# A change to a kernel

A Trainium2 kernel in raw Bass for eight cores. Each change is traced through the code before it is run; then its result is given, and at the end why.

## The inputs

From the reference program:

~~~python
D_MODEL = 1024
BATCH = 8
SEQ = 4096
DEPTH = 1
D_MIX = 2 * D_MODEL
GMLP_WIDTH = D_MIX // 2
GMLP_HEAD_DIM = 128
GMLP_HEADS = GMLP_WIDTH // GMLP_HEAD_DIM
GMLP_CHUNK = 128
SSD_WIDTH = D_MIX - GMLP_WIDTH
SSD_HEAD_DIM = 64
SSD_HEADS = SSD_WIDTH // SSD_HEAD_DIM
SSD_GROUPS = 2
SSD_STATE = 128
SSD_CHUNK = 128
CONV_WIDTH = 5
CONV_CH = SSD_WIDTH + 2 * SSD_GROUPS * SSD_STATE
DT_MIN = 1e-3
DT_MAX = 1e-1
IN_COLS = 2 * GMLP_WIDTH + SSD_WIDTH + CONV_CH + 2 * SSD_HEADS
IN_SPLITS = [2 * GMLP_WIDTH, 2 * GMLP_WIDTH + SSD_WIDTH, 2 * GMLP_WIDTH + SSD_WIDTH + CONV_CH]
N_EGROUPS = 4
EXPERTS_PER_GROUP = 8
N_EXPERTS = N_EGROUPS * EXPERTS_PER_GROUP
TOP_K_IN_GROUP = 2
D_EXPERT = D_MODEL // 4
N_MOD = 6
EPS = 1e-6
kernel_name = 'hymba_gmlp_ssd_hiermoe_adaln_encoder'
def setup_inputs(seed: int = 0) -> dict:
    key = jax.random.key(seed)
    ks = jax.random.split(key, 32)
    nrm = jax.random.normal
    L = DEPTH
    def gain(k, shape):
        return 1.0 + 0.01 * nrm(k, shape, jnp.float32)
    def small(k, shape):
        return 0.01 * nrm(k, shape, jnp.float32)
    dt = jnp.exp(jax.random.uniform(ks[14], (L, SSD_HEADS)) * (math.log(DT_MAX) - math.log(DT_MIN)) + math.log(DT_MIN))
    dt_bias_f = dt + jnp.log(-jnp.expm1(-dt))
    dt2 = jnp.exp(jax.random.uniform(ks[15], (L, SSD_HEADS)) * (math.log(DT_MAX) - math.log(DT_MIN)) + math.log(DT_MIN))
    dt_bias_b = dt2 + jnp.log(-jnp.expm1(-dt2))
    return {
        'x': nrm(ks[0], (BATCH, SEQ, D_MODEL), jnp.float32),
        'c': nrm(ks[1], (BATCH, D_MODEL), jnp.float32),
        'w_ada': nrm(ks[2], (L, D_MODEL, N_MOD * D_MODEL), jnp.float32) * D_MODEL ** -0.5,
        'b_ada': small(ks[3], (L, N_MOD * D_MODEL)),
        'norm1_g': gain(ks[4], (L, D_MODEL)),
        'w_in': nrm(ks[5], (L, D_MODEL, IN_COLS), jnp.float32) * D_MODEL ** -0.5,
        'b_in': small(ks[6], (L, IN_COLS)),
        'gmlp_ln_g': gain(ks[7], (L, GMLP_WIDTH)),
        'gmlp_ln_b': small(ks[8], (L, GMLP_WIDTH)),
        'gmlp_w_s': nrm(ks[9], (L, GMLP_HEADS, GMLP_CHUNK, GMLP_CHUNK), jnp.float32) * GMLP_CHUNK ** -0.5,
        'gmlp_b_s': gain(ks[10], (L, GMLP_HEADS, GMLP_CHUNK)),
        'gmlp_out_g': gain(ks[11], (L, GMLP_WIDTH)),
        'conv_w': nrm(ks[12], (L, CONV_WIDTH, CONV_CH), jnp.float32) * CONV_WIDTH ** -0.5,
        'conv_b': small(ks[13], (L, CONV_CH)),
        'a_log_f': jnp.log(jax.random.uniform(ks[16], (L, SSD_HEADS), jnp.float32, 1.0, 16.0)),
        'a_log_b': jnp.log(jax.random.uniform(ks[17], (L, SSD_HEADS), jnp.float32, 1.0, 16.0)),
        'dt_bias_f': dt_bias_f,
        'dt_bias_b': dt_bias_b,
        'd_skip': gain(ks[18], (L, SSD_HEADS)),
        'ssd_norm_g': gain(ks[19], (L, SSD_WIDTH)),
        'w_out': nrm(ks[20], (L, D_MIX, D_MODEL), jnp.float32) * D_MIX ** -0.5,
        'norm2_g': gain(ks[21], (L, D_MODEL)),
        'w_router_g': nrm(ks[22], (L, D_MODEL, N_EGROUPS), jnp.float32) * D_MODEL ** -0.5,
        'b_router_g': small(ks[23], (L, N_EGROUPS)),
        'w_router_e': nrm(ks[24], (L, N_EGROUPS, D_MODEL, EXPERTS_PER_GROUP), jnp.float32) * D_MODEL ** -0.5,
        'b_router_e': small(ks[25], (L, N_EGROUPS, EXPERTS_PER_GROUP)),
        'w1': nrm(ks[26], (L, N_EXPERTS, D_MODEL, D_EXPERT), jnp.float32) * D_MODEL ** -0.5,
        'w3': nrm(ks[27], (L, N_EXPERTS, D_MODEL, D_EXPERT), jnp.float32) * D_MODEL ** -0.5,
        'w2': nrm(ks[28], (L, N_EXPERTS, D_EXPERT, D_MODEL), jnp.float32) * D_EXPERT ** -0.5,
        'final_g': gain(ks[29], (D_MODEL,)),
    }
~~~

## The kernel

This version passes the check below. Parts that the changes do not touch are left out, as marked.

~~~python
import contextlib
import numpy as np
import ml_dtypes
import concourse.bass as bass
import concourse.mybir as mybir
from concourse.bass_utils import run_bass_kernel_spmd
F32 = mybir.dt.float32
BF16 = mybir.dt.bfloat16
I32 = mybir.dt.int32
ALU = mybir.AluOpType
AF = mybir.ActivationFunctionType
AX = mybir.AxisListType
# ... lines 13 to 22 left out
        self.sem, self.n = sem, 0
    def up(self):
        self.n += 1
        return self.sem, 1
class Again:
    def __init__(self, sem, base, step):
        self.sem, self.base, self.step = sem, base, step
# ... lines 30 to 43 left out
def bcl(ap, shape):
    return ap.unsqueeze(2).to_broadcast(list(shape))
def bcm(ap, shape):
    return ap.unsqueeze(1).to_broadcast(list(shape))
def flat(t):
    return t[:].rearrange("p a b -> p (a b)")
def build_nc(S):
    TL, CPT = 512, 4
    NT, NCH = S // TL, S // 128
    NTL = (2 * S - 32) // 128 + 32
    LB = NCH - 1
# ... lines 55 to 66 left out
    w_in = din("w_in", [D, 4640])
# ... lines 68 to 103 left out
    P = Area(nc, lo, nc.sbuf_top)
    cbf = P.take("cbf_t", [128, 3 * 128 + 2 * 512], BF16)
    ident_bf, ones_bf, SL_bf = [cbf[:, i * 128:(i + 1) * 128] for i in range(3)]
    mk = [cbf[:, 384:896], cbf[:, 896:1408]]
    cf = P.take("cf_t", [128, 4, 128], F32)
    ident_f, ones_f, U_f, L_f = [cf[:, i, :] for i in range(4)]
# ... lines 110 to 120 left out
    E_F = P.take("E_F", [128, NCH, 16], F32)
    dec_F = P.take("dec_F", [128, NCH, 16], F32)
# ... lines 123 to 130 left out
    A = Area(nc, a0, a0 + 49664)
# ... lines 132 to 135 left out
    K = Area(nc, D0.hi, nc.sbuf_top)
    winx = A.take("winx", [128, 8, 1568], BF16)
    hT = [A.take("hT%d" % i, [128, 8, TL], BF16) for i in range(2)]
    xnb = [A.take("xnb%d" % i, [128, D], BF16) for i in range(4)]
# ... lines 140 to 144 left out
    pre = [D0.take("pre0", [128, 12, TL + 4], BF16), K.take("pre1", [128, 12, TL + 4], BF16), D2.take("pre2", [128, 12, TL + 4], BF16)]
    xs = [K.take("xs%d" % i, [128, 16, 64], BF16) for i in range(2)]
    Bt = [K.take("Bt%d" % i, [128, 256], BF16) for i in range(2)]
# ... lines 148 to 150 left out
    xw = K.take("xw", [128, 16, 64], BF16)
    cbk = [K.take("cbk%d" % i, [128, D], BF16) for i in range(2)]
    scT = [K.take("scT%d" % i, [128, 2, 128], BF16) for i in range(2)]
    dw = K.take("dw", [128, 9, CPT * 32], F32)
    E_B = K.take("E_B", [128, 3, CPT, 16], F32)
    W_B = K.take("W_B", [128, 3, CPT, 16], F32)
    dec_B = K.take("dec_B", [128, 3, CPT, 16], F32)
    sp = K.take("sp", [128, CPT, 2, 3, 16], BF16)
# ... lines 159 to 165 left out
    carry = K.take("carry", [128, 16, 64], F32)
# ... lines 167 to 209 left out
    ytm = K.take("ytm", [128, 16, 64], F32)
    xw2 = K.take("xw2", [128, 16, 64], BF16)
    cyf = K.take("cyf", [128, 16, 64], F32)
    cyb = [K.take("cyb%d" % i, [128, D], BF16) for i in range(2)]
    yTa = K.take("yTa", [128, 8, 128], BF16)
    yTb = [K.take("yTb%d" % i, [128, 8, 128], BF16) for i in range(2)]
# ... lines 216 to 244 left out
    PS = es.enter_context(nc.psum_tensor("PS", [128, 8 * 512], F32))
    def bk(b, n=1):
        return PS[:, b * 512:(b + n) * 512]
# ... lines 248 to 251 left out
    p_xT, p_md, p_pj, p_cv, p_raw, p_cs, p_ct, p_gt = [sem("p_" + i) for i in "xT md pj cv raw cs ct gt".split()]
    p_bs, p_xs, p_E, p_y, p_yo, p_S, p_fin = [sem("p_" + i) for i in "bs xs E y yo S fin".split()]
    a_c, a_sq, a_ev, a_cv, a_sc, a_E, a_cb, a_sp, a_dx, a_dg = [sem("a_" + i) for i in "c sq ev cv sc E cb sp dx dg".split()]
    v_q, v_ab, v_md, v_xn, v_hT, v_ed, v_raw, v_na, v_da, v_w, v_sp, v_ct, v_gt = \
        [sem("v_" + i) for i in "q ab md xn hT ed raw na da w sp ct gt".split()]
    v_xs, v_xw, v_y, v_yo, v_ca, v_g, v_jb = [sem("v_" + i) for i in "xs xw y yo ca g jb".split()]
    g_ms = sem("g_ms")
    d_c, d_c2, d_sel, d_tok, d_modr, d_cs, d_z, d_wc = [sem("d_" + i) for i in "c c2 sel tok modr cs z wc".split()]
    d_x, d_ada, d_wx, d_jb, d_wo = sems("d_x", 4), sems("d_ada", 6), sems("d_wx", 3), sems("d_jb", 2), sems("d_wo", 2)
# ... lines 261 to 268 left out
    JL = [STEPS[k] for k in sorted(STEPS)]
    JN = {j: i for i, j in enumerate(JL)}
    FIN = {1: 0, 4: 1, 5: 2, 6: 3}
    def sl_of(s):
        return slice(2 + (3 - s) * 128, 2 + (4 - s) * 128)
    def pe_backward(e):
        e.wait_ge(d_c, 96)
        e.wait_ge(v_xn, 4)
        for kp in range(4):
            pb = bk(kp).bitcast(BF16)
            for k2 in range(2):
                for c4 in range(4):
                    k = kp * 2 + k2
                    ins = e.transpose(out=pb[:, k2 * 512 + c4 * 128:k2 * 512 + (c4 + 1) * 128], in_=xnb[c4][:, k * 128:(k + 1) * 128],
                                      identity=ident_bf)
# ... lines 284 to 317 left out
        def emat(i, q):
            n, s = i // 4, i % 4
            if q == 0:
                e.wait_ge(v_gt, n + 1)
            e.wait_ge(d_RR[q], 16 * (i + 1))
            for d in range(2):
                if q > 0:
                    e.wait_ge(a_E, 8 * i + 2 * (q - 1) + d + 1)
                elif s > 0:
                    e.wait_ge(a_E, 8 * (i - 1) + 6 + d + 1)
                e.matmul(bk(2 + d), lhsT=gT[n % 2][:, (3 - s) * 2 + d, :], rhs=RR[:, d, q * 512:(q + 1) * 512], start=True, stop=False)
                e.matmul(bk(2 + d), lhsT=ident_bf, rhs=mk[d], start=False, stop=True).then_inc(p_E, 1)
        def ymat(i):
            n, s = i // 4, i % 4
            pr, sl = pre[n % 3], sl_of(s)
            e.wait_ge(v_g, 2 * i + 2)
            if i < LB:
                e.wait_ge(v_ca, i + 1)
            for j in range(8):
                e.matmul(bk(6, 2)[:, j * 128:(j + 1) * 128], lhsT=pr[:, j, sl], rhs=Ddiag[:, j, :], start=True, stop=False)
                for h in (2 * j, 2 * j + 1):
# ... lines 339 to 451 stand in the diff
                    if p + 1 < NT:
                        e.wait_ge(v_hT, 8 * (p + 1) + 8)
                    elif n >= 0:
                        e.wait_ge(a_sc, i + 1)
                    pb = bk(5).bitcast(BF16)
                    for c4 in range(4):
                        for d in range(2):
                            ins = e.transpose(out=pb[0:48, (c4 * 2 + d) * 128:(c4 * 2 + d + 1) * 128], in_=gp[:, c4, d].rearrange("p a h -> p (a h)"),
                                              identity=ident_bf)
                    ins.then_inc(p_gt, 1)
                if g == 8 and p in FIN:
                    e.wait_ge(v_jb, JN["row", FIN[p], 7] + 1)
                    if n >= 0:
                        e.wait_ge(v_ca, i + 1)
# ... lines 466 to 473 left out
    def act_backward(e):
# ... lines 475 to 478 left out
        def square(n, s):
            e.wait_ge(d_x[s], 16 * (n + 1))
            if 4 * n + s > 0:
                e.wait_ge(a_sq, 4 * n + s)
            e.activation(out=junk[:], in_=xin[s][:], func=AF.Square, accum_out=st[n % 2][:, s:s + 1]).then_inc(a_sq, 1)
# ... lines 484 to 501 left out
        def expo(i, q):
            for d in range(2):
                e.wait_ge(p_E, 8 * i + 2 * q + d + 1)
                if d == 0 and q == 0 and i >= 2:
                    e.wait_ge(p_y, i - 1)
                if d == 1 and i >= 1 and q % 2 == 0:
                    e.wait_ge(v_g, 2 * (i - 1) + q // 2 + 1)
                o = Ef[i % 2] if d == 0 else Eb
                e.activation(out=o[:, q * 4:(q + 1) * 4, :].rearrange("p h l -> p (h l)"), in_=bk(2 + d), func=AF.Exp).then_inc(a_E, 1)
        for p in range(NT + 2):
            n = p - 2
            for s in range(4):
                i = 4 * n + s
                if n >= 0:
                    e.wait_ge(p_bs, i + 1)
                    if i >= 2:
                        e.wait_ge(v_g, 2 * i - 2)
                    e.activation(out=flat(scT[i % 2]), in_=bk(5)[:, 256:512], func=AF.Copy)
                    if i >= 2:
                        e.wait_ge(p_S, i - 1)
                        e.wait_ge(d_B[i % 2], 16 * (i // 2))
                    e.activation(out=Bt[i % 2][:], in_=bk(5).bitcast(BF16)[:, 0:256], func=AF.Copy).then_inc(a_sc, 1)
                    expo(i, 0)
# ... lines 525 to 545 stand in the diff
                    e.activation(out=dw[:, 2, :], in_=dw[:, 2, :], func=AF.Exp).then_inc(a_sp, 1)
                    e.wait_ge(a_sp, 2 * p + 1)
                    e.activation(out=dw[:, 2, :], in_=dw[:, 2, :], func=AF.Ln, bias=1.0, scale=1.0).then_inc(a_sp, 1)
                if p < NT and s == 1:
                    t0 = 4 * (NT - 1 - p)
                    cs4, tot4 = [dw[:, k, :].rearrange("p (c h) -> p c h", h=32) for k in (4, 5)]
                    e.wait_ge(v_w, p + 1)
                    e.activation(out=dw[:, 7, :], in_=dw[:, 1, :], func=AF.Ln)
                    e.activation(out=dw[:, 6, :], in_=dw[:, 6, :], func=AF.Exp)
                    e.activation(out=dec_F[:, t0:t0 + 4, :], in_=tot4[:, :, 0:16], func=AF.Exp)
# ... lines 556 to 561 stand in the diff
                    e.wait_ge(p_cv, 12 * (p - 1) + g + 1)
                    e.activation(out=pre[(p - 1) % 3][:, j, 2:2 + TL], in_=bk(g % 4), func=AF.Silu, bias=convb_t[:, j:j + 1],
                                 scale=1.0).then_inc(a_cv, 1)
# ... lines 565 to 582 left out
    def dve_backward(v, Q):
# ... lines 584 to 597 left out
        def hTev(n, kp, bank):
            v.wait_ge(p_xT, 4 * n + kp + 1)
            if n >= 2 and kp == 0:
                v.wait_ge(d_hT[n % 2], 64 * (n // 2))
            for k2 in range(2):
                k = 2 * kp + k2
                v.tensor_scalar(out=hT[n % 2][:, k, :], in0=bk(bank).bitcast(BF16)[:, k2 * 512:(k2 + 1) * 512], scalar1=G1[:, k:k + 1],
                                scalar2=modc[:, k:k + 1], op0=ALU.mult, op1=ALU.add).then_inc(v_hT, 1)
# ... lines 606 to 629 left out
        for kp in range(4):
# ... lines 631 to 656 left out
        def dt_tail(p, s):
            t0 = 4 * (NT - 1 - p)
            if s == 0:
                v.wait_ge(v_raw, p + 1)
                if p > 0:
                    v.wait_ge(a_dx, p)
                v.tensor_scalar(out=m_, in0=dt_, scalar1=0.0, scalar2=None, op0=ALU.max).then_inc(*Q.up())
                v.wait_ge(Q.sem, Q.n)
                v.scalar_tensor_tensor(out=na, in0=m_, scalar=-2.0, in1=dt_, op0=ALU.mult, op1=ALU.add).then_inc(v_na, 1)
            if s == 2:
                v.wait_ge(a_dx, p + 1)
                v.tensor_tensor(out=W_F[:, t0:t0 + 4, :], in0=v3(w_)[:, :, 0:16], in1=v3(dt_)[:, :, 0:16], op=ALU.mult).then_inc(*Q.up())
                v.tensor_tensor(out=W_B[:, p % 3], in0=v3(w_)[:, :, 16:32], in1=v3(dt_)[:, :, 16:32], op=ALU.mult).then_inc(*Q.up())
                v.tensor_tensor(out=g_, in0=g_, in1=cs, op=ALU.subtract).then_inc(*Q.up())
                r4 = r_.rearrange("p (c d h) -> p c d h", d=2, h=16)
                for src, tile in ((cs, sp), (g_, gp)):
                    s4 = src.rearrange("p (c d h) -> p c d h", d=2, h=16)
                    v.wait_ge(Q.sem, Q.n)
                    v.tensor_copy(out=tile[:, :, :, 0, :], in_=s4).then_inc(*Q.up())
                    v.wait_ge(Q.sem, Q.n)
                    v.tensor_tensor(out=r4, in0=s4, in1=tile[:, :, :, 0, :], op=ALU.subtract).then_inc(*Q.up())
                    v.wait_ge(Q.sem, Q.n)
                    v.tensor_copy(out=tile[:, :, :, 1, :], in_=r4).then_inc(*Q.up())
                    v.wait_ge(Q.sem, Q.n)
                    v.tensor_tensor(out=tile[:, :, :, 2, :], in0=r4, in1=tile[:, :, :, 1, :], op=ALU.subtract).then_inc(
                        *(Q.up() if tile is sp else (v_sp, 1)))
        def job(key):
# ... lines 684 to 700 left out
            if j[0] == "wo":
# ... lines 702 to 704 left out
                v.scalar_tensor_tensor(out=wob[kc % 2][:], in0=b[:], scalar=ngc[:, kc:kc + 1], in1=acc[:], op0=ALU.mult, op1=ALU.mult).then_inc(v_jb, 1)
        def gated(i, g):
            hs = slice(g * 8, g * 8 + 8)
            v.wait_ge(a_E, 8 * i + 4 * g + 4)
            v.wait_ge(a_sc, i + 1)
            v.tensor_tensor(out=Ef[i % 2][:, hs, :], in0=Ef[i % 2][:, hs, :], in1=Eb[:, hs, :], op=ALU.add).then_inc(*Q.up())
            v.wait_ge(Q.sem, Q.n)
            v.tensor_tensor(out=Ef[i % 2][:, hs, :], in0=Ef[i % 2][:, hs, :], in1=bcm(scT[i % 2][:, g, :], [128, 8, 128]), op=ALU.mult).then_inc(v_g, 1)
        def y_add(i):
            v.wait_ge(p_y, i + 1)
            if i == 0:
                v.tensor_copy(out=yt[0][:], in_=bk(6, 2)).then_inc(v_y, 1)
# ... lines 717 to 782 stand in the diff
                v.wait_ge(p_gt, p + 1)
                if p == 0:
                    v.wait_ge(g_ms, 1)
                v.tensor_copy(out=gT[p % 2][0:48].rearrange("p c l -> p (c l)"), in_=bk(5).bitcast(BF16)[0:48, 0:1024]).then_inc(v_gt, 1)
            if (p, 4, 0) in STEPS:
                job(STEPS[p, 4, 0])
        gated(LB, 1)
        y_add(LB)
    pieces = []
    for n in range(32):
        for h in range(2):
            pieces.append((wc_d[n * 128:(n + 1) * 128, h * 2048:(h + 1) * 2048], w13p[n * 128:(n + 1) * 128, h * 2048:(h + 1) * 2048]))
# ... lines 795 to 807 stand in the diff
        for k in range(NPB):
            g.wait_ge(v_xs, k + 3)
            g.dma_start(out=pieces[k][0], in_=pieces[k][1]).then_inc(d_wc, 16)
    def sp_backward(q):
# ... lines 812 to 820 left out
        for k in range(8):
            if k >= 6:
                q.wait_ge(v_ab, k - 5)
            q.dma_start(out=adab[k % 6][:], in_=w_ada[k * 128:(k + 1) * 128, 0:2048]).then_inc(d_ada[k % 6], 16)
# ... lines 825 to 830 stand in the diff
            q.dma_start(out=gT[d][48:51].rearrange("p c l -> p (c l)"), in_=sel_d[48:51, 0:1024]).then_inc(d_sel, 16)
        q.dma_start(out=tok_d.rearrange("(p n) o -> p (n o)", p=128), in_=flat(carry)[:, 0:32 * S // 128]).then_inc(d_tok, 16)
        for s in range(4):
            q.wait_ge(v_xn, s + 1)
            xload(1, s)
        def jload(L):
            if L >= len(JL):
                return
            if L >= 2:
                q.wait_ge(v_jb, L - 1)
# ... lines 841 to 924 left out
    p_z, p_u, p_v, p_Tb, p_Ta, p_mx, p_op, p_Th, p_lg, p_rt = [sem("p_" + i) for i in "z u v Tb Ta mx op Th lg rt".split()]
    a_z, a_gu, a_gv, a_sv, a_sb, a_sg, a_s1, a_cy, a_ya, a_h2 = [sem("a_" + i) for i in "z gu gv sv sb sg s1 cy ya h2".split()]
    v_yt, v_cf, v_x2, v_R, v_yb, v_vn, v_Tb, v_Ta, v_yz, v_mx, v_g2, v_x1, v_h2, v_lg, v_sl, v_rp, v_ix = \
        [sem("v_" + i) for i in "yt cf x2 R yb vn Tb Ta yz mx g2 x1 h2 lg sl rp ix".split()]
    g_f = sem("g_f")
    d_wz, d_wl, d_f, d_f2, d_f3, d_tk = [sem("d_" + i) for i in "wz wl f f2 f3 tk".split()]
    d_h, d_xr, d_x1 = sems("d_h", 3), sems("d_xr", 3), sems("d_x1", 3)
# ... lines 932 to 934 left out
    NO = NCH - 1
    def upto(c):
        return max(0, min(c, NCH))
    def pe_forward(e):
        e.wait_ge(d_f, 6 * 16)
        e.wait_ge(v_ct, NT)
        for h in range(8):
            ins = e.matmul(bk(4)[:, h:h + 1], lhsT=gt[:, h * 128:(h + 1) * 128], rhs=ones_f[:, 0:1], start=True, stop=True)
        ins.then_inc(p_md, 1)
        def gproj(c, seg, b, done):
            for n in range(2):
                c0 = seg * 1024 + n * 512
                for k in range(8):
                    e.matmul(bk(b + n), lhsT=hTc[c % 3][:, k, :], rhs=wz[:, k, c0:c0 + 512], start=(k == 0), stop=False)
                ins = e.matmul(bk(b + n), lhsT=e0[:], rhs=bias3[:, seg, n * 512:(n + 1) * 512], start=False, stop=True)
            ins.then_inc(done, 1)
        def smat(c):
            e.wait_ge(v_x2, c + 1)
            e.wait_ge(d_bc[c % 2], 32 * (c // 2 + 1))
            e.wait_ge(v_mx, upto(c - 1))
            for g in range(2):
                ins = e.matmul(bk(6 + g), lhsT=BCc[c % 2][:, 0, g * 128:(g + 1) * 128],
                               rhs=xw2[:, g * 8:(g + 1) * 8, :].rearrange("p h d -> p (h d)"), start=True, stop=True)
            ins.then_inc(p_S, 1)
        def transp8(src, b, done):
            pb = bk(b).bitcast(BF16)
            for k in range(8):
                ins = e.transpose(out=pb[:, k * 128:(k + 1) * 128], in_=src[:, k * 128:(k + 1) * 128], identity=ident_bf)
            ins.then_inc(done, 1)
        for f in range(NCH + 4):
            a1, a2, a3 = 0 <= f - 1 < NCH, 0 <= f - 2 < NCH, 0 <= f - 3 < NCH
# ... lines 966 to 971 stand in the diff
                    e.wait_ge(a_h2, upto(f - 3))
                    e.wait_ge(v_lg, upto(f - 3))
                    if f < 4:
                        e.wait_ge(v_Tb, f - 1)
                        e.wait_ge(v_Ta, upto(f - 2))
                    for g in range(2):
# ... lines 978 to 991 stand in the diff
                if f == 0:
                    smat(0)
            if a1:
                if f < NCH:
                    e.wait_ge(v_yt, f)
                else:
                    e.wait_ge(a_h2, upto(f - 3))
                e.wait_ge(v_yb, f)
                transp8(yb, 4, p_Tb)
            if a2:
                e.wait_ge(a_ya, f - 1)
                e.wait_ge(v_lg, upto(f - 3))
                transp8(ya, 5, p_Ta)
# ... lines 1005 to 1014 left out
            if f >= 7 and f % 4 == 3:
                r = (f - 7) // 4
                e.wait_ge(v_sl, r + 1)
                e.wait_ge(v_Tb, upto(f))
                e.wait_ge(a_h2, upto(f - 3))
# ... lines 1020 to 1026 left out
                ins.then_inc(p_rt, 1)
            if a2:
# ... lines 1029 to 1040 stand in the diff
            if a3:
                e.wait_ge(v_h2, f - 2)
                e.wait_ge(v_Tb, upto(f))
# ... lines 1044 to 1046 left out
            if f < NCH:
                e.wait_ge(a_gu, f + 1)
                gproj(f, 1, 2, p_v)
            if a3:
                e.wait_ge(a_h2, f - 2)
                e.wait_ge(v_Ta, upto(f - 1))
# ... lines 1053 to 1055 left out
    def act_forward(e):
# ... lines 1057 to 1059 left out
        for f in range(NCH + 4):
            a1, a2, a3 = 0 <= f - 1 < NCH, 0 <= f - 2 < NCH, 0 <= f - 3 < NCH
# ... lines 1062 to 1108 left out
    def dve_forward(v, Q):
        v3 = lambda t: t[:].rearrange("p (h d) -> p h d", d=128)
        h3 = lambda ap: ap.rearrange("p (h d) -> p h d", d=64)
        def xw2op(c):
            v.wait_ge(d_xl[c % 2], 16 * (c // 2 + 1))
            if c > 0:
                v.wait_ge(p_S, NO + c)
            v.tensor_tensor(out=xw2[:], in0=xsc[c % 2][:], in1=bcl(W_F[:, c, :], [128, 16, 64]), op=ALU.mult).then_inc(v_x2, 1)
# ... lines 1117 to 1137 left out
        def own():
            v.wait_ge(Q.sem, Q.n)
# ... lines 1140 to 1150 left out
        def router_a(r):
            c0 = 4 * r
# ... lines 1153 to 1178 left out
        def router_b(r):
            c0 = 4 * r
# ... lines 1181 to 1191 left out
            for k, oh in ((0, 7), (1, 9)):
# ... lines 1193 to 1195 left out
                v.tensor_reduce(out=t1(k), in_=T(oh), axis=AX.X, op=ALU.add).then_inc(*Q.up())
                own()
# ... lines 1198 to 1211 stand in the diff
                v.wait_ge(a_sg, upto(f - 1))
                v.wait_ge(a_s1, upto(f - 2))
                if a1:
# ... lines 1215 to 1219 left out
                    own()
                    v.tensor_scalar(out=S_[:, 0:1], in0=S_[:, 6:7], scalar1=R_[:, 6:7], scalar2=1.0 / D, op0=ALU.add,
# ... lines 1222 to 1227 stand in the diff
                v.tensor_tensor(out=R_[:, 7:8], in0=R_[:, 5:6], in1=R_[:, 0:1], op=ALU.mult).then_inc(*Q.up())
                v.wait_ge(p_Tb, f - 1)
# ... lines 1230 to 1238 left out
            if f < NCH - 1:
                v.wait_ge(p_S, NO + f + 1)
                if f == 0:
                    v.tensor_copy(out=flat(cyf), in_=bk(6, 2)).then_inc(v_cf, 1)
# ... lines 1243 to 1248 stand in the diff
                if c >= 2:
                    v.wait_ge(d_h2[c % 2], 16 * (c // 2))
# ... lines 1251 to 1262 stand in the diff
                if f > 0:
                    v.wait_ge(v_yt, f)
                    v.tensor_tensor(out=y_[:], in0=y_[:], in1=ytm[:], op=ALU.add).then_inc(*Q.up())
                    own()
                v.wait_ge(a_z, f + 1)
                v.tensor_tensor(out=flat(y_), in0=flat(y_), in1=zs[:], op=ALU.mult).then_inc(v_yz, 1)
            if a1:
                v.wait_ge(p_mx, f)
                v.wait_ge(a_ya, f - 1)
                v.tensor_tensor(out=gt[:], in0=bk(6, 2), in1=flat(CB), op=ALU.add).then_inc(v_mx, 1)
                v.wait_ge(v_mx, f)
                v.wait_ge(a_gu, f)
                v.tensor_tensor(out=gt[:], in0=gt[:], in1=gu[(f - 1) % 2][:], op=ALU.mult).then_inc(v_g2, 1)
            if f >= 7 and f % 4 == 3:
# ... lines 1277 to 1284 stand in the diff
                v.wait_ge(d_xr[c % 3], 16 * (c // 3 + 1))
                v.tensor_tensor(out=xr[c % 3][:], in0=bk(0, 2), in1=xr[c % 3][:], op=ALU.add).then_inc(v_x1, 1)
# ... lines 1287 to 1448 left out
        def own():
            v.wait_ge(Q.sem, Q.n)
# ... lines 1451 to 1748 left out
def prep_inputs(inp, b):
# ... lines 1750 to 1753 left out
    S = m["x"].shape[0]
# ... lines 1755 to 1801 left out
def kernel(**inputs):
    x = np.asarray(inputs["x"])
    B, S, _ = x.shape
    if S not in _NC_CACHE:
# ... lines 1806 to 1820 left out
~~~

## The check

Each version is built for the chip and then run in the instruction-level simulator with its race detector on. The run must end, and the outputs must be finite and agree with the reference within bounds. A version can fail by a data race, a semaphore race, a deadlock, NaN or inf, wrong values, a read of memory that it has not written, or a refusal by the build. The simulator fills memory that was never written with NaN and refuses most reads of bytes that still belong to an earlier tile.

## Change 1, to the kernel above

~~~diff
--- before.py
+++ after.py
@@ -339,113 +339,147 @@
                     ins = e.matmul(bk(6, 2)[:, h * 64:(h + 1) * 64], lhsT=Ef[i % 2][:, h, :], rhs=xs[i % 2][:, h, :], start=False,
                                    stop=(h == 2 * j + 1))
             ins.then_inc(p_y, 1)
+        def bsmat(p, s):
+            n = p - 2
+            i, sl, pr = 4 * n + s, sl_of(s), pre[n % 3]
+            if s == 0:
+                e.wait_ge(a_cv, 12 * n + 4)
+                if p - 1 < NT:
+                    e.wait_ge(v_gt, p)
+            elif p + 1 < NT:
+                e.wait_ge(v_hT, 8 * (p + 1) + 2 * s)
+            if i > 0:
+                e.wait_ge(a_sc, i)
+            pb = bk(5).bitcast(BF16)
+            for g in range(2):
+                e.transpose(out=pb[:, g * 128:(g + 1) * 128], in_=pr[:, 8 + g, sl], identity=ident_bf)
+            for g in range(2):
+                ins = e.matmul(bk(5)[:, 256 + g * 128:256 + (g + 1) * 128], lhsT=pr[:, 8 + g, sl], rhs=pr[:, 10 + g, sl], start=True, stop=True)
+            ins.then_inc(p_bs, 1)
+        def xsmat(p, s):
+            n = p - 2
+            i, sl, pr = 4 * n + s, sl_of(s), pre[n % 3]
+            if s == 0:
+                e.wait_ge(a_cv, 12 * n + 12)
+                if p - 1 < NT:
+                    e.wait_ge(v_ct, p)
+            if i > 0:
+                e.wait_ge(v_xs, i)
+            if s == 1 and p < NT:
+                e.wait_ge(v_raw, p + 1)
+            if s == 2 and p < NT:
+                e.wait_ge(v_w, p + 1)
+            pb = bk(4).bitcast(BF16)
+            for j in range(8):
+                ins = e.transpose(out=pb[:, j * 128:(j + 1) * 128], in_=pr[:, j, sl], identity=ident_bf)
+            ins.then_inc(p_xs, 1)
+        def yofmat(i):
+            n, s = i // 4, i % 4
+            e.wait_ge(a_cb, i)
+            e.wait_ge(v_y, i)
+            for g in range(2):
+                ins = e.matmul(bk(6 + g), lhsT=pre[n % 3][:, 10 + g, sl_of(s)], rhs=cbk[i % 2][:, g * 512:(g + 1) * 512], start=True, stop=True)
+            ins.then_inc(p_yo, 1)
+        def smat_b(p, i):
+            e.wait_ge(a_sc, i + 1)
+            e.wait_ge(v_xw, i + 1)
+            if i > 0:
+                e.wait_ge(v_yo, i)
+            else:
+                e.wait_ge(v_jb, JN["bias", 0] + 1)
+            for g in range(2):
+                ins = e.matmul(bk(6 + g), lhsT=Bt[i % 2][:, g * 128:(g + 1) * 128],
+                               rhs=xw[:, g * 8:(g + 1) * 8, :].rearrange("p h d -> p (h d)"), start=True, stop=True)
+            ins.then_inc(p_S, 1)
+        def xnmat(p, kp, i):
+            if kp == 0:
+                e.wait_ge(v_xn, 4 * (p + 1) + 4)
+            if i >= 0:
+                e.wait_ge(a_sc, i + 1)
+            elif kp > 0:
+                e.wait_ge(v_hT, 8 * (p + 1) + 2 * kp)
+            elif p == 1:
+                e.wait_ge(v_gt, 1)
+            pb = bk(5).bitcast(BF16)
+            for k2 in range(2):
+                for c4 in range(4):
+                    k = kp * 2 + k2
+                    ins = e.transpose(out=pb[:, k2 * 512 + c4 * 128:k2 * 512 + (c4 + 1) * 128], in_=xnb[c4][:, k * 128:(k + 1) * 128],
+                                      identity=ident_bf)
+            ins.then_inc(p_xT, 1)
+        def dtmat(p, s, i):
+            if i >= 0:
+                e.wait_ge(v_xs, i + 1)
+            if s == 0:
+                if p == 0:
+                    e.wait_ge(v_md, 1)
+                    e.wait_ge(d_wx[2], 16)
+                elif p == 1:
+                    e.wait_ge(v_ct, 1)
+                for c4 in range(4):
+                    for k in range(8):
+                        ins = e.matmul(bk(4)[:, c4 * 32:(c4 + 1) * 32], lhsT=hT[p % 2][:, k, c4 * 128:(c4 + 1) * 128], rhs=winx[:, k, 1536:1568],
+                                       start=(k == 0), stop=(k == 7))
+                ins.then_inc(p_raw, 1)
+            if s == 1:
+                e.wait_ge(v_da, p + 1)
+                d3 = dw[:, 3, :].rearrange("p (c h) -> p c h", h=32)
+                o3 = bk(4)[:, 0:128].rearrange("p (c h) -> p c h", h=32)
+                e.matmul(o3[:, :, 0:16], lhsT=U_f, rhs=d3[:, :, 0:16], start=True, stop=True)
+                e.matmul(o3[:, :, 16:32], lhsT=L_f, rhs=d3[:, :, 16:32], start=True, stop=True)
+                e.matmul(bk(4)[:, 128:256], lhsT=ones_f, rhs=dw[:, 3, :], start=True, stop=True).then_inc(p_cs, 1)
+            if s == 3:
+                e.wait_ge(v_sp, p + 1)
+                pb = bk(4).bitcast(BF16)
+                for c4 in range(4):
+                    ins = e.transpose(out=pb[0:96, c4 * 128:(c4 + 1) * 128], in_=sp[:, c4].rearrange("p d a h -> p (d a h)"), identity=ident_bf)
+                ins.then_inc(p_ct, 1)
         for p in range(NT + 2):
             n = p - 2
-            pr = pre[n % 3]
             for s in range(4):
-                i, sl = 4 * n + s, sl_of(s)
+                i = 4 * n + s
                 if n >= 0:
-                    if s == 0:
-                        e.wait_ge(a_cv, 12 * n + 12)
-                        if p - 1 < NT:
-                            e.wait_ge(v_gt, p)
-                    elif p + 1 < NT:
-                        e.wait_ge(v_hT, 8 * (p + 1) + 2 * s)
-                    if i > 0:
-                        e.wait_ge(a_sc, i)
-                    pb = bk(5).bitcast(BF16)
-                    for g in range(2):
-                        e.transpose(out=pb[:, g * 128:(g + 1) * 128], in_=pr[:, 8 + g, sl], identity=ident_bf)
-                    for g in range(2):
-                        ins = e.matmul(bk(5)[:, 256 + g * 128:256 + (g + 1) * 128], lhsT=pr[:, 8 + g, sl], rhs=pr[:, 10 + g, sl], start=True, stop=True)
-                    ins.then_inc(p_bs, 1)
-                    if i > 0:
-                        e.wait_ge(v_xs, i)
-                    if s == 0 and p - 1 < NT:
-                        e.wait_ge(v_ct, p)
-                    if s == 1 and p < NT:
-                        e.wait_ge(v_raw, p + 1)
-                    if s == 2 and p < NT:
-                        e.wait_ge(v_w, p + 1)
-                    pb = bk(4).bitcast(BF16)
-                    for j in range(8):
-                        ins = e.transpose(out=pb[:, j * 128:(j + 1) * 128], in_=pr[:, j, sl], identity=ident_bf)
-                    ins.then_inc(p_xs, 1)
-                    emat(i, 0)
+                    bsmat(p, s)
+                    if s > 0:
+                        xsmat(p, s)
+                        emat(i, 0)
                 if p < NT:
                     proj(p, 3 * s)
                 if n >= 0:
-                    if i > 0:
-                        if s == 0 and p - 1 in FIN:
-                            e.wait_ge(v_jb, JN["bias", FIN[p - 1]] + 1)
+                    if s == 0:
+                        xsmat(p, s)
+                        emat(i, 0)
+                        if i > 0:
+                            if p - 1 in FIN:
+                                e.wait_ge(v_jb, JN["bias", FIN[p - 1]] + 1)
+                            ymat(i - 1)
+                        emat(i, 1)
+                    else:
+                        emat(i, 1)
                         ymat(i - 1)
-                    emat(i, 1)
-                    if i > 0:
-                        e.wait_ge(a_cb, i)
-                        e.wait_ge(v_y, i)
-                        for g in range(2):
-                            ins = e.matmul(bk(6 + g), lhsT=pr[:, 10 + g, sl], rhs=cbk[i % 2][:, g * 512:(g + 1) * 512], start=True, stop=True)
-                        ins.then_inc(p_yo, 1)
                 if p < NT:
                     proj(p, 3 * s + 1)
-                if p + 1 < NT:
-                    e.wait_ge(v_xn, 4 * (p + 1) + 4)
-                    if n >= 0:
-                        e.wait_ge(a_sc, i + 1)
-                    elif s > 0:
-                        e.wait_ge(v_hT, 8 * (p + 1) + 2 * s)
-                    elif p == 1:
-                        e.wait_ge(v_gt, 1)
-                    pb = bk(5).bitcast(BF16)
-                    for k2 in range(2):
-                        for c4 in range(4):
-                            k = s * 2 + k2
-                            ins = e.transpose(out=pb[:, k2 * 512 + c4 * 128:k2 * 512 + (c4 + 1) * 128], in_=xnb[c4][:, k * 128:(k + 1) * 128],
-                                              identity=ident_bf)
-                    ins.then_inc(p_xT, 1)
-                if n >= 0 and p < NT and s != 2:
-                    e.wait_ge(v_xs, i + 1)
-                if p < NT and s == 0:
-                    if p == 0:
-                        e.wait_ge(v_md, 1)
-                        e.wait_ge(d_wx[2], 16)
-                    elif p == 1:
-                        e.wait_ge(v_ct, 1)
-                    for c4 in range(4):
-                        for k in range(8):
-                            ins = e.matmul(bk(4)[:, c4 * 32:(c4 + 1) * 32], lhsT=hT[p % 2][:, k, c4 * 128:(c4 + 1) * 128], rhs=winx[:, k, 1536:1568],
-                                           start=(k == 0), stop=(k == 7))
-                    ins.then_inc(p_raw, 1)
-                if p < NT and s == 1:
-                    e.wait_ge(v_da, p + 1)
-                    d3 = dw[:, 3, :].rearrange("p (c h) -> p c h", h=32)
-                    o3 = bk(4)[:, 0:128].rearrange("p (c h) -> p c h", h=32)
-                    e.matmul(o3[:, :, 0:16], lhsT=U_f, rhs=d3[:, :, 0:16], start=True, stop=True)
-                    e.matmul(o3[:, :, 16:32], lhsT=L_f, rhs=d3[:, :, 16:32], start=True, stop=True)
-                    e.matmul(bk(4)[:, 128:256], lhsT=ones_f, rhs=dw[:, 3, :], start=True, stop=True).then_inc(p_cs, 1)
-                if p < NT and s == 3:
-                    e.wait_ge(v_sp, p + 1)
-                    pb = bk(4).bitcast(BF16)
-                    for c4 in range(4):
-                        ins = e.transpose(out=pb[0:96, c4 * 128:(c4 + 1) * 128], in_=sp[:, c4].rearrange("p d a h -> p (d a h)"), identity=ident_bf)
-                    ins.then_inc(p_ct, 1)
                 if n >= 0:
-                    if i < LB:
-                        e.wait_ge(a_sc, i + 1)
-                        e.wait_ge(v_xw, i + 1)
-                        if i > 0:
-                            e.wait_ge(v_yo, i)
-                        elif p - 1 in FIN:
-                            e.wait_ge(v_jb, JN["bias", 0] + 1)
-                        for g in range(2):
-                            ins = e.matmul(bk(6 + g), lhsT=Bt[i % 2][:, g * 128:(g + 1) * 128],
-                                           rhs=xw[:, g * 8:(g + 1) * 8, :].rearrange("p h d -> p (h d)"), start=True, stop=True)
-                        ins.then_inc(p_S, 1)
                     emat(i, 2)
+                    if i > 0:
+                        yofmat(i)
+                if 0 < p < NT - 1:
+                    xnmat(p, s, i)
+                if p == 0 and s >= 2:
+                    xnmat(p, 2 * s - 4, i)
+                if p < NT and s != 2:
+                    dtmat(p, s, i)
+                if n >= 0 and s < 3:
+                    emat(i, 3)
                 if p < NT:
                     proj(p, 3 * s + 2)
+                if p == 0 and s >= 2:
+                    xnmat(p, 2 * s - 3, i)
                 if n >= 0:
-                    emat(i, 3)
+                    if s == 3:
+                        emat(i, 3)
+                    if i < LB:
+                        smat_b(p, i)
             i = 4 * n + 3
             for g in range(12):
                 if g == 4 and p < NT:
@@ -525,21 +559,23 @@
                 if p < NT:
                     evict(p, 3 * s)
                 if n >= 0:
+                    if i > 0:
+                        e.wait_ge(v_ca, i)
+                        if i >= 2:
+                            e.wait_ge(p_yo, i - 2)
+                        e.activation(out=cbk[i % 2][:], in_=flat(carry), func=AF.Copy).then_inc(a_cb, 1)
                     expo(i, 1)
                 if p < NT:
                     evict(p, 3 * s + 1)
                 if n >= 0:
                     expo(i, 2)
+                    if s < 3:
+                        expo(i, 3)
                 if p < NT:
                     evict(p, 3 * s + 2)
-                if n >= 0:
+                if n >= 0 and s == 3:
                     expo(i, 3)
-                    if i < LB:
-                        e.wait_ge(v_ca, i + 1)
-                        if i >= 1:
-                            e.wait_ge(p_yo, i - 1)
-                        e.activation(out=cbk[(i + 1) % 2][:], in_=flat(carry), func=AF.Copy).then_inc(a_cb, 1)
-                if p + 2 < NT:
+                if 0 < p < NT - 2:
                     square(p + 2, s)
                 if p < NT and s == 0:
                     e.wait_ge(v_na, p + 1)
@@ -556,6 +592,9 @@
                     e.activation(out=dec_B[:, p % 3], in_=tot4[:, :, 16:32], func=AF.Exp)
                     e.activation(out=E_F[:, t0:t0 + 4, :], in_=cs4[:, :, 0:16], func=AF.Exp)
                     e.activation(out=E_B[:, p % 3], in_=cs4[:, :, 16:32], func=AF.Exp).then_inc(a_dx, 1)
+            if p == 0:
+                for s in range(4):
+                    square(2, s)
             if 1 <= p <= NT:
                 for g in range(12):
                     j = (g + 8) % 12
@@ -717,66 +756,80 @@
             else:
                 v.wait_ge(v_yo, i)
                 v.tensor_tensor(out=yt[i % 2][:], in0=bk(6, 2), in1=yt[i % 2][:], op=ALU.add).then_inc(v_y, 1)
+        def carry_add(i):
+            v.wait_ge(p_S, i + 1)
+            if i == 0:
+                v.wait_ge(d_tok, 16)
+                v.tensor_copy(out=flat(carry), in_=bk(6, 2)).then_inc(v_ca, 1)
+            else:
+                v.wait_ge(Q.sem, Q.n)
+                v.tensor_tensor(out=flat(carry), in0=flat(carry), in1=bk(6, 2), op=ALU.add).then_inc(v_ca, 1)
+        def edges(p):
+            v.wait_ge(a_ev, 12 * p + 12)
+            R = pre[p % 3][:, :, TL + 2:TL + 4]
+            if p == 0:
+                v.memset(R, 0.0).then_inc(*Q.up())
+            else:
+                v.tensor_copy(out=R, in_=pre[(p - 1) % 3][:, :, 2:4]).then_inc(*Q.up())
+                v.tensor_copy(out=pre[(p - 1) % 3][:, :, 0:2], in_=pre[p % 3][:, :, TL:TL + 2]).then_inc(v_ed, 1)
         for p in range(NT + 2):
             n = p - 2
             r = n % 3
             for s in range(4):
                 i, c4 = 4 * n + s, 3 - s
+                if n >= 0 and s > 0:
+                    carry_add(i - 1)
                 if p < NT and s == 1:
                     dt_head(p)
                 if n >= 0:
-                    if i > 0:
-                        gated(i - 1, 1)
                     v.wait_ge(p_xs, i + 1)
                     if i >= 2:
                         v.wait_ge(p_y, i - 1)
                         v.wait_ge(d_xs[i % 2], 16 * (i // 2))
                     v.tensor_copy(out=flat(xs[i % 2]), in_=bk(4).bitcast(BF16)).then_inc(v_xs, 1)
+                    if s > 0:
+                        gated(i - 1, 1)
                     if i < LB:
                         v.wait_ge(v_xs, i + 1)
                         if i > 0:
                             v.wait_ge(p_S, i)
                         v.tensor_tensor(out=xw[:], in0=xs[i % 2][:], in1=bcl(W_B[:, r, c4, :], [128, 16, 64]), op=ALU.mult).then_inc(v_xw, 1)
-                        if i > 0:
-                            v.wait_ge(a_cb, i)
-                            v.tensor_tensor(out=carry[:], in0=carry[:], in1=bcl(dec_B[:, r, c4, :], [128, 16, 64]), op=ALU.mult).then_inc(*Q.up())
                     if i > 0:
                         y_add(i - 1)
+                        if i < LB:
+                            v.wait_ge(a_cb, i)
+                            v.wait_ge(v_ca, i)
+                            v.tensor_tensor(out=carry[:], in0=carry[:], in1=bcl(dec_B[:, r, c4, :], [128, 16, 64]), op=ALU.mult).then_inc(*Q.up())
+                    gated(i, 0)
+                    if i > 0:
                         v.wait_ge(p_yo, i)
                         if i >= 2:
                             v.wait_ge(d_y[i % 2], 16 * (i // 2))
                         v.tensor_tensor(out=yt[i % 2][:].rearrange("p (h d) -> p h d", d=64), in0=bk(6, 2).rearrange("p (h d) -> p h d", d=64),
                                         in1=bcl(E_B[:, r, c4, :], [128, 16, 64]), op=ALU.mult).then_inc(v_yo, 1)
-                if p + 1 < NT:
+                if 0 < p < NT - 1:
                     hTev(p + 1, s, 5)
+                if p == 0 and s >= 2:
+                    hTev(1, 2 * s - 4, 5)
                 if p < NT:
                     dt_read(p, s)
-                if n >= 0 and i < LB:
-                    v.wait_ge(p_S, i + 1)
-                    if i == 0:
-                        v.wait_ge(d_tok, 16)
-                        v.tensor_copy(out=flat(carry), in_=bk(6, 2)).then_inc(v_ca, 1)
-                    else:
-                        v.wait_ge(Q.sem, Q.n)
-                        v.tensor_tensor(out=flat(carry), in0=flat(carry), in1=bk(6, 2), op=ALU.add).then_inc(v_ca, 1)
+                if p == 0 and s >= 2:
+                    hTev(1, 2 * s - 3, 5)
+                if p < NT and s == 0:
+                    dt_tail(p, s)
                 if (p, s, 0) in STEPS:
                     job(STEPS[p, s, 0])
-                if n >= 0:
-                    gated(i, 0)
-                if p < NT:
+                if p < NT and s == 3:
+                    edges(p)
+                if p < NT and s > 0:
                     dt_tail(p, s)
                 if (p, s, 1) in STEPS:
                     job(STEPS[p, s, 1])
-            if p < NT:
-                v.wait_ge(a_ev, 12 * p + 12)
-                R = pre[p % 3][:, :, TL + 2:TL + 4]
-                if p == 0:
-                    v.memset(R, 0.0).then_inc(*Q.up())
-                else:
-                    v.tensor_copy(out=R, in_=pre[(p - 1) % 3][:, :, 2:4]).then_inc(*Q.up())
-                    v.tensor_copy(out=pre[(p - 1) % 3][:, :, 0:2], in_=pre[p % 3][:, :, TL:TL + 2]).then_inc(v_ed, 1)
-            elif p == NT:
+            if p == NT:
                 v.memset(pre[(p - 1) % 3][:, :, 0:2], 0.0).then_inc(v_ed, 1)
+            if n >= 0 and 4 * n + 3 < LB:
+                carry_add(4 * n + 3)
+                gated(4 * n + 3, 1)
             if p + 2 < NT:
                 front(p + 2)
             if p < NT:
@@ -795,13 +848,17 @@
         pieces.append((wc_d[n * 128:(n + 1) * 128, 4096:6144], w2p[n * 128:(n + 1) * 128, :]))
     NPB = 28
     def pool_backward(g):
+        def wxload(q):
+            c0, c1 = ((0, 512), (512, 1024), (1024, 1568))[q]
+            g.dma_start(out=winx[:, :, c0:c1], in_=w_in[:, 3072 + c0:3072 + c1].rearrange("(k p) c -> p k c", p=128)).then_inc(d_wx[q], 16)
+        wxload(0)
         g.memset(flat(RR).bitcast(F32), 0.0).then_inc(g_ms, 1)
         for i in range(2):
             ins = g.memset(flat(gT[i]).bitcast(F32), 0.0)
         g.memset(flat(carry), FAR).then_inc(g_ms, 1)
-        g.wait_ge(d_ada[5], 16)
-        for q, (c0, c1) in enumerate(((0, 512), (512, 1024), (1024, 1568))):
-            g.dma_start(out=winx[:, :, c0:c1], in_=w_in[:, 3072 + c0:3072 + c1].rearrange("(k p) c -> p k c", p=128)).then_inc(d_wx[q], 16)
+        g.wait_ge(d_ada[1], 32)
+        wxload(1)
+        wxload(2)
         for k in range(8):
             g.wait_ge(a_ev, 12 + 3 * k)
             g.dma_start(out=wz_d[k * 128:(k + 1) * 128, :], in_=w_in[k * 128:(k + 1) * 128, 0:3072]).then_inc(d_z, 16)
@@ -825,6 +882,7 @@
             if k == 1:
                 for s in range(4):
                     xload(0, s)
+        q.wait_ge(d_ada[1], 32)
         q.wait_ge(g_ms, 2)
         for d in range(2):
             q.dma_start(out=RR[0:48, d, :], in_=sel_d[0:48, :]).then_inc(d_sel, 16)
@@ -966,6 +1024,14 @@
             if f == 0:
                 e.wait_ge(v_md, 2)
             if f < NCH:
+                if 0 < f < NCH - 1:
+                    smat(f)
+                if f == 0:
+                    e.wait_ge(d_wz, 128)
+                    e.wait_ge(g_f, 1)
+                e.wait_ge(d_h[f % 3], 16 * (f // 3 + 1))
+                e.wait_ge(v_x1, upto(f - 2))
+                gproj(f, 2, 0, p_z)
                 if f > 0:
                     e.wait_ge(d_bc[f % 2], 32 * (f // 2 + 1))
                     e.wait_ge(a_cy, f)
@@ -978,14 +1044,6 @@
                         ins = e.matmul(bk(4 + g), lhsT=BCc[f % 2][:, 1, g * 128:(g + 1) * 128], rhs=cyb[f % 2][:, g * 512:(g + 1) * 512],
                                        start=True, stop=True)
                     ins.then_inc(p_yo, 1)
-                if 0 < f < NCH - 1:
-                    smat(f)
-                if f == 0:
-                    e.wait_ge(d_wz, 128)
-                    e.wait_ge(g_f, 1)
-                e.wait_ge(d_h[f % 3], 16 * (f // 3 + 1))
-                e.wait_ge(v_x1, upto(f - 2))
-                gproj(f, 2, 0, p_z)
                 if f > 0:
                     e.wait_ge(a_gv, f)
                 gproj(f, 0, 2, p_u)
@@ -1029,12 +1087,13 @@
                 if f == 2:
                     e.wait_ge(d_wl, 256)
                 e.wait_ge(v_Tb, f - 1)
-                e.wait_ge(v_Ta, f - 1)
                 if f < NCH:
                     e.wait_ge(a_z, f + 1)
                 e.wait_ge(v_x1, f - 2)
                 for n in range(2):
                     for q, kc in enumerate(list(range(8, 16)) + list(range(8))):
+                        if n == 0 and q == 8:
+                            e.wait_ge(v_Ta, f - 1)
                         l = yTa[:, kc, :] if kc < 8 else yTb[f % 2][:, kc - 8, :]
                         ins = e.matmul(bk(n), lhsT=l, rhs=wout3[:, kc, n * 512:(n + 1) * 512], start=(q == 0), stop=(q == 15))
                 ins.then_inc(p_op, 1)
@@ -1198,14 +1257,12 @@
                 v.tensor_copy(out=idx_all[:, c0:c0 + 4, k], in_=t1(k)).then_inc(*(Q.up() if k == 0 else (v_ix, 1)))
         for f in range(NCH + 4):
             a1, a2, a3 = 0 <= f - 1 < NCH, 0 <= f - 2 < NCH, 0 <= f - 3 < NCH
-            if 1 <= f < NCH:
-                v.wait_ge(p_yo, NO + f)
-                own()
-                v.tensor_tensor(out=ytm[:], in0=h3(bk(4, 2)), in1=bcl(E_F[:, f, :], [128, 16, 64]), op=ALU.mult).then_inc(v_yt, 1)
-                if f < NCH - 1:
-                    v.wait_ge(a_cy, f)
-                    v.tensor_tensor(out=cyf[:], in0=cyf[:], in1=bcl(dec_F[:, f, :], [128, 16, 64]), op=ALU.mult).then_inc(*Q.up())
-                    ncarry = Q.n
+            if f + 1 < NCH - 1:
+                xw2op(f + 1)
+            if 1 <= f < NCH - 1:
+                v.wait_ge(a_cy, f)
+                v.tensor_tensor(out=cyf[:], in0=cyf[:], in1=bcl(dec_F[:, f, :], [128, 16, 64]), op=ALU.mult).then_inc(*Q.up())
+                ncarry = Q.n
             if 1 <= f < NCH + 3:
                 S_, R_ = ST[(f - 1) % 2], RS[f % 2]
                 v.wait_ge(a_sv, upto(f))
@@ -1222,6 +1279,10 @@
                                     op1=ALU.mult).then_inc(*Q.up())
                 root(v, Q, rtn[:, 0, :], rtn[:, 1, :], rtn[:, 2, :], S_[:, 0:5], R_[:, 0:5], neps[:], (v_R, 1))
                 v.wait_ge(v_R, f)
+            if 1 <= f < NCH:
+                v.wait_ge(p_yo, NO + f)
+                own()
+                v.tensor_tensor(out=ytm[:], in0=h3(bk(4, 2)), in1=bcl(E_F[:, f, :], [128, 16, 64]), op=ALU.mult).then_inc(v_yt, 1)
             if a1:
                 yf = flat(yv[(f - 1) % 2])
                 R_ = RS[f % 2]
@@ -1243,6 +1304,12 @@
                 else:
                     v.wait_ge(Q.sem, ncarry)
                     v.tensor_tensor(out=flat(cyf), in0=flat(cyf), in1=bk(6, 2), op=ALU.add).then_inc(v_cf, 1)
+            if a1:
+                v.wait_ge(p_Tb, f)
+                v.tensor_copy(out=flat(yTb[(f - 1) % 2]), in_=bk(4).bitcast(BF16)).then_inc(v_Tb, 1)
+            if a2:
+                v.wait_ge(p_Ta, f - 1)
+                v.tensor_copy(out=flat(yTa), in_=bk(5).bitcast(BF16)).then_inc(v_Ta, 1)
             if a3:
                 c = f - 3
                 h_, x_ = h2[c % 2], xr[c % 3]
@@ -1251,12 +1318,6 @@
                 v.scalar_tensor_tensor(out=h_[:], in0=x_[:], scalar=RS[f % 2][:, 4:5], in1=G2_bc[:], op0=ALU.mult, op1=ALU.mult).then_inc(*Q.up())
                 own()
                 v.tensor_tensor(out=h_[:], in0=h_[:], in1=sh2_bc[:], op=ALU.add).then_inc(v_h2, 1)
-            if a1:
-                v.wait_ge(p_Tb, f)
-                v.tensor_copy(out=flat(yTb[(f - 1) % 2]), in_=bk(4).bitcast(BF16)).then_inc(v_Tb, 1)
-            if a2:
-                v.wait_ge(p_Ta, f - 1)
-                v.tensor_copy(out=flat(yTa), in_=bk(5).bitcast(BF16)).then_inc(v_Ta, 1)
             if f < NCH:
                 y_ = yv[f % 2]
                 v.wait_ge(d_yl[f % 2], 16 * (f // 2 + 1))
@@ -1277,8 +1338,6 @@
                 v.wait_ge(p_rt, (f - 7) // 4 + 1)
                 own()
                 v.tensor_copy(out=rp[:], in_=bk(4)[:, 0:160]).then_inc(v_rp, 1)
-            if f + 1 < NCH - 1:
-                xw2op(f + 1)
             if a2:
                 c = f - 2
                 v.wait_ge(p_op, c + 1)
~~~

### Trace

**Step 1. Diff in order, S = 4096 (NT 8, NCH 32, LB 31, NO 31).**
- PE backward: inline blocks become `bsmat`, `xsmat`, `yofmat`, `smat_b`, `xnmat`, `dtmat` (banks 4 to 7). At s = 0 `proj(p, 0)` moves ahead of `xsmat`, and the `a_cv` wait splits into 12n+4 and 12n+12. For p = 0 the transposes of tile 1 move to s = 2, 3.
- ACT backward: the `cbk` copy moves from the end of step i to step i+1, `expo(i,3)` moves up for s < 3, and `square(2, s)` moves after p = 0.
- DVE backward: `carry_add`, `edges`, `gated` and `dt_tail` are reordered.
- Pool and SP: `wxload(0)` goes first; waits on `d_ada[1]` reach 32.
- PE forward: `smat(f)` and the z projection go ahead of the `p_yo` matmuls; the `v_Ta` wait moves inside the output projection.
- DVE forward: `xw2op(f+1)` moves to the head of the trip, `ytm` goes after the root, Tb/Ta evictions go before h2.

**Step 2. `cbk` and `a_cb`.** Previously step i filled `cbk[(i+1)%2]` after `v_ca` i+1. Now step i fills `cbk[i%2]` after `v_ca` i, so the count after it is still i. `yofmat` first runs at i = 1, so `p_yo` i-2 covers `yofmat(i-2)`, the last reader of that slot. The multiply on `carry` waits `a_cb` i and `v_ca` i, and `carry_add(i)` waits `Q.n`. The chain is sound for i = 1, 2 and 30; at i = 31 neither the multiply nor `smat_b` runs.

**Step 3. Does the backward step deadlock?** At i = 9 (p = 4, s = 1), DVE takes `p_S` 9 from the previous step's `smat_b`, then `p_xs` 10, and `gated(8,1)` on `a_E` 72, already issued. PE's `ymat(8)` then has `v_g` 18 and `v_ca` 9. `y_add(8)`, `a_cb` 9 and `yofmat(9)` follow. At s = 3 `edges(p)` waits `a_ev` 12p+12. PE issues `proj(p,11)` before `emat(i,3)` there, and ACT evicts before `expo(i,3)`, so the later `gated(4n+3,1)` does not stand in front of it. No cycle appears in the printed lines.

**Step 4. Bank 5 and the transposes of tile 1.** At p = 0, `xnmat` 0 to 3 waits `v_hT` 10, 12, 14 for kp 1 to 3, and `hTev(1, kp)` issues in the same order. For p = 1, kp = 0 waits `v_gt` 1. For p of 2 to 6 `a_sc` i+1 precedes `xnmat`, and the next `bsmat` waits 8(p+1)+2s. The counts match.

**Step 5. Bank 4.** `xsmat` waits `v_ct` p at s = 0, `v_raw` at s = 1 and `v_w` at s = 2; `dtmat` waits `v_xs` i+1. Each producer sits in an earlier DVE action.

**Step 6. Does `proj(p,0)` still have the conv banks free?** `bsmat` at s = 0 now waits only `a_cv` 12n+4, enough for channels 8 to 11, which conv handles first. The conv's eviction on ACT reads `bk(g % 4)`, and the full 12n+12 comes in `xsmat`, now after `proj(p,0)`. Whether `proj` carries its own wait, and which bank it uses, is left out. This stays open and unscored. `emat(i,0)`, on banks 2 and 3, does follow the full wait.

**Step 7. Pre slots, `edges`, start-up.** `ymat(i-1)` at s = 0 reads the slot that tile p refills, and it still precedes `emat(i,1)`, so an eviction waiting for it can proceed. `edges` runs after `a_ev` 12p+12 and before conv of tile p-1. On start-up, k = 1 and k = 7 both raise `d_ada[1]`, so 32 requires both. `g_ms` 2 is raised before Pool's wait, so SP is not stuck.

**Step 8. Forward Tb, Ta, h2.** Output projection order is kc 8 to 15, then 0 to 7; `yTa` is first used at q = 8, where `v_Ta` f-1 is waited. `yTb[(f-1)%2]` is overwritten after the previous DVE trip waited for that projection through `p_op`. These hold.

**Step 9. Does `xw2op` at the head hang?** At f = 0 it is `xw2op(1)` and waits `p_S` NO+1, that is `smat(0)`. PE reaches that after the z and u projections without needing DVE's trip 0. `xw2` itself is overwritten only after its reader finished.

**Step 10. Banks 6 and 7 around `smat`.** `smat(f)` writes them with waits `v_x2` f+1, `d_bc` and `v_mx` upto(f-1).
- Middle trip f = 10: `v_mx` 9 comes from DVE's `gt` operation in trip 9, after that trip's `v_cf` add. Ordered.
- f = 1: `v_mx` upto(0) = 0, no wait. The remaining waits are `v_x2` 2 and the load.

The bank still holds `smat(0)`, read by `v.tensor_copy(out=flat(cyf), in_=bk(6, 2)).then_inc(v_cf, 1)` in DVE trip 0.

In the old order `smat(1)` stood behind `e.wait_ge(a_cy, f)`, whose copy of `cyf` needs that result, and `xw2op(1)` came after the copy, so `v_x2` 2 also proved it done. Both covers are gone: `xw2op(1)` now precedes the copy in DVE's queue, and the `a_cy` 1 wait comes after `smat(1)` and the z projection.

**Step 11. Could another line order it?** After `smat(0)` PE runs `gproj(0, 1, 2, p_v)` behind `a_gu` 1, fed by `p_u`, which is raised before `smat(0)`. At f = 0, a1, a2 and a3 are all false. Then trip 1 opens directly with `smat(1)`. The mixing matmul at f = 0 does not exist, so its own wait cannot help. An unshown ACT order (the `cyb` copy ahead of `gu`) or an unconditional wait in lines 1005 to 1014 could order it; no printed line does. The Trainium skill says engines synchronise only through semaphores and that a TensorE write meeting a VectorE read in one bank and quadrant is a collision. The time taken by the v projection in between is not an order.

**Step 12. Weighing.** The backward rearrangement is consistent apart from the unshown `proj` wait. The forward one removes the only visible orders between the `cyf` copy of banks 6 and 7 and `smat(1)`, at a boundary trip where `v_mx` is zero. The forecast is a data race on those banks, found at the start of the forward part; the unseen lines leave some chance of a pass.

Verdict before the run: it fails with a data race (chance of passing: 27 in 100).

### Result

The version failed with a data race.

~~~text
PsumBankConflict: PSUM bank conflict (core 0): PE WRITE(PS) and the earlier DVE READ(PS) both use PSUM bank 6, partitions 0-31, and nothing orders them: the earlier instruction is DVE instruction #741 and engine PE is only synchronized with DVE instructions through #740.
Prior Instruction I-18174 : DVE TensorCopy out=[dt.float32@cyf_171_set:[[1024, 128], [1, 1024]]] in=[dt.float32@PS_set+3072:[[4096, 128], [1, 1024]]]  update:S[v_cf]++1
Current Instruction I-5050 :  PE Matmult out=[dt.float32@PS_set+3072:[[4096, 128], [1, 512]]] in=[dt.bfloat16@xw2_170_set:[[1024, 128], [1, 512]], dt.bfloat16@BCc1_166_set:[[512, 128], [1, 128]]] start_tensor_calc=True stop_tensor_calc=True tile_size=(128, 128) tile_position=(0, 0) 
~~~

## Trying a fix

Step 10 found this fault. DVE #741 is the trip-0 `cyf` copy of banks 6 and 7; PE I-5050 is the first matmul of `smat(1)`. Its `v_x2` 2 likely supplies #740. `smat(c)` must wait for `v_cf` c.

~~~diff
--- before.py
+++ after.py
@@ -1008,4 +1008,5 @@
             ins.then_inc(done, 1)
         def smat(c):
+            e.wait_ge(v_cf, c)
             e.wait_ge(v_x2, c + 1)
             e.wait_ge(d_bc[c % 2], 32 * (c // 2 + 1))
~~~

`v_cf` reaches c in DVE trip c-1, after `smat(c - 1)` and without needing `smat(c)`, so the wait orders the bank reuse and closes no cycle. Later trips already had that order through `v_mx`. The next increment needs `smat(c)`, so it follows the wait. The remaining risk is a left-out reload of `BCc` that counts only `p_S`, since the `p_yo` matmuls now follow `smat(f)`. A pass is somewhat more likely. Chance of passing: 66 in 100.

The patched version passed the check.

The pass, with this one line added, bears out that the order which the wait on `v_cf` 1 gives was the missing one; the patched version was not run on a chip. The patch cures the fault and keeps the change whole, giving up only the chance for `smat(1)` to start before the `cyf` copy ends. From c = 2 on, `v_mx` already gives that order. That `v_x2` 2 supplies #740, and the forecast's worry over the `BCc` reload, are guesses at left-out lines.

## Why change 1 failed

One PSUM bank and quadrant shared by two engines needs a semaphore order between them. The message enforces this, and the Trainium skill's page "PSUM — Partial Sum Buffer" says that a TensorE write meeting a VectorE read there raises a hardware error and mostly gives the reader wrong data. Before the change, DVE's queue order behind `v_x2` 2 and PE's earlier wait on `a_cy` 1 protected the copy. A chip is exposed whenever the two overlap.

The trace in hindsight. The forecast was right, by the right cause: steps 10 and 11 decided it, down to banks 6 and 7, the `cyf` copy and `smat(1)`. Step 11 left two covers open in unprinted lines, the ACT order and lines 1005 to 1014; the message's "only synchronized with DVE instructions through #740" settles that neither orders the copy. Step 6 rested on the left-out `proj` and left its bank wait open; the patched version has that backward order too, since the repair adds one forward line, so the check found nothing there.

To carry over. When a producer operation or a consumer matmul moves earlier in a software pipeline, list which waits covered the previous reader of the PSUM bank only through queue order, and test the first trips, where clamped counts such as `upto(c - 1)` are zero.
